# A change to a kernel

A Trainium2 kernel in raw Bass. Each change is traced through the code before it is run; then its result is given, and at the end why.

## The inputs

From the reference program:

~~~python
D_MODEL = 1024
BATCH = 1
SEQ = 1024
DEPTH = 1
CHUNK = 64
N_META = 16
Q_BLOCK = 128
NEG_INF = -1e30
RMS_EPS = 1e-6
ROPE_BASE = 10000.0
MLA_HEADS = 8
MLA_Q_LORA = 256
MLA_KV_LORA = 128
MLA_NOPE = 64
MLA_ROPE = 32
MLA_V = 64
DSA_HEADS = 8
DSA_HEAD_DIM = 64
IDX_HEADS = 8
IDX_DIM = 64
K_SEL_MAX = 256
REL_BUCKETS = 32
REL_MAX_DIST = 128
N_GROUPS = 4
EXPERTS_PER_GROUP = 8
N_EXPERTS = N_GROUPS * EXPERTS_PER_GROUP
TOP_K_EXPERTS = 2
D_EXPERT = 256
MOE_BLOCK = 128
IN_SPLITS = (
    MLA_Q_LORA,
    MLA_KV_LORA,
    MLA_ROPE,
    DSA_HEADS * DSA_HEAD_DIM,
    DSA_HEADS * DSA_HEAD_DIM,
    DSA_HEADS * DSA_HEAD_DIM,
    IDX_HEADS * IDX_DIM,
    IDX_DIM,
    IDX_HEADS,
    D_MODEL,
    D_MODEL,
)
IN_COLS = (MLA_Q_LORA + MLA_KV_LORA + MLA_ROPE + 3 * DSA_HEADS * DSA_HEAD_DIM
           + IDX_HEADS * IDX_DIM + IDX_DIM + IDX_HEADS + 2 * D_MODEL)
kernel_name = "hybrid_mla_dsa_hmoe_chunk_causal"
_drawn_inputs = setup_inputs
def setup_inputs(seed: int = 0) -> dict:
    key = jax.random.key(seed)
    ks = jax.random.split(key, 24)
    f32 = jnp.float32
    nrm = lambda k, shape, fan: jax.random.normal(k, shape, f32) * (fan ** -0.5)
    gain = lambda k, shape: 1.0 + 0.05 * jax.random.normal(k, shape, f32)
    H_A_OUT = MLA_HEADS * MLA_V
    H_B_OUT = DSA_HEADS * DSA_HEAD_DIM
    return {
        "x": jax.random.normal(ks[0], (BATCH, SEQ, D_MODEL), f32),
        "meta_tokens": jax.random.normal(ks[1], (N_META, D_MODEL), f32),
        "norm_mix_g": gain(ks[2], (DEPTH, D_MODEL)),
        "w_in": nrm(ks[3], (DEPTH, D_MODEL, IN_COLS), D_MODEL),
        "mla_cq_norm_g": gain(ks[4], (DEPTH, MLA_Q_LORA)),
        "mla_ckv_norm_g": gain(ks[5], (DEPTH, MLA_KV_LORA)),
        "w_mla_uq": nrm(ks[6], (DEPTH, MLA_Q_LORA, MLA_HEADS * (MLA_NOPE + MLA_ROPE)), MLA_Q_LORA),
        "w_mla_ukv": nrm(ks[7], (DEPTH, MLA_KV_LORA, MLA_HEADS * (MLA_NOPE + MLA_V)), MLA_KV_LORA),
        "w_branch_a": nrm(ks[8], (DEPTH, H_A_OUT, D_MODEL), H_A_OUT),
        "w_branch_b": nrm(ks[9], (DEPTH, H_B_OUT, D_MODEL), H_B_OUT),
        "w_out": nrm(ks[10], (DEPTH, D_MODEL, D_MODEL), D_MODEL),
        "rel_bias": 0.5 * jax.random.normal(ks[11], (REL_BUCKETS, DSA_HEADS), f32),
        "norm_ffn_g": gain(ks[12], (DEPTH, D_MODEL)),
        "w_router_group": nrm(ks[13], (DEPTH, D_MODEL, N_GROUPS), D_MODEL),
        "b_router_group": 0.01 * jax.random.normal(ks[14], (DEPTH, N_GROUPS), f32),
        "w_router_expert": nrm(ks[15], (DEPTH, D_MODEL, N_EXPERTS), D_MODEL),
        "b_router_expert": 0.01 * jax.random.normal(ks[16], (DEPTH, N_EXPERTS), f32),
        "w_exp_gate": nrm(ks[17], (DEPTH, N_EXPERTS, D_MODEL, D_EXPERT), D_MODEL),
        "w_exp_up": nrm(ks[18], (DEPTH, N_EXPERTS, D_MODEL, D_EXPERT), D_MODEL),
        "w_exp_down": nrm(ks[19], (DEPTH, N_EXPERTS, D_EXPERT, D_MODEL), D_EXPERT),
        "norm_final_g": gain(ks[20], (D_MODEL,)),
    }
def setup_inputs(seed=0):
    import zlib
    import numpy as np
    out = dict(_drawn_inputs(seed))
    spreads = {}
    factors = {'mla_cq_norm_g': 3.721,
     'mla_ckv_norm_g': 3.914,
     'b_router_group': 13.826,
     'b_router_expert': 13.754,
     'rel_bias': 3.605}
    for name, (base, spread) in spreads.items():
        noise = np.random.default_rng([zlib.crc32(name.encode()), seed]).standard_normal(out[name].shape)
        drawn = base * np.exp(spread * noise) if base else spread * noise
        out[name] = __import__('jax').numpy.asarray(drawn.astype(out[name].dtype))
    for name, factor in factors.items():
        out[name] = (out[name] * factor).astype(out[name].dtype)
    return out
~~~

## The kernel

This version passes the check below. Parts that the changes do not touch are left out, as marked.

~~~python
from contextlib import ExitStack
import numpy as np
import concourse.bass as bass
from concourse import mybir
ALU = mybir.AluOpType
ACT = mybir.ActivationFunctionType
AX = mybir.AxisListType
F32 = mybir.dt.float32
F32R = mybir.dt.float32r
BF16 = mybir.dt.bfloat16
I32 = mybir.dt.int32
P = 128
D = 1024
T = 1024
META = 16
L = META + T
KT = D // P
# ... lines 18 to 20 left out
QL, KVL, ROPE, NOPE, VD = 256, 128, 32, 64, 64
H = 8
# ... lines 23 to 26 left out
BUCKETS, MAXD = 32, 128
# ... lines 28 to 32 left out
REL = L + P
# ... lines 34 to 37 left out
def constants():
# ... lines 39 to 50 left out
    for at, table in ((K_COS, np.cos(ang)), (K_SIN, np.sin(ang))):
# ... lines 52 to 61 left out
    hot = np.zeros((BUCKETS, REL), np.float32)
    hot[bucket, np.arange(REL)] = 1.0
    return c, hot
def hybrid_layer(nc, a, out):
    ctx = ExitStack()
    with ctx:
        base = (nc.sbuf_base if isinstance(nc.sbuf_base, int) else nc.sbuf_base()) + 31 & ~31
        def at(name, shape, dt, off):
            return nc.alloc_sbuf_tensor_at(name, shape, dt, offset=base + off)
        in_use = []
        def sem(name):
            in_use.append(nc.alloc_semaphore(name=name))
            return in_use[-1]
        def recycle():
            with nc.Block() as blk:
                @blk.gpsimd
                def _(pool):
# ... lines 79 to 88 left out
        def dram(name, shape, dt):
            return nc.dram_tensor(name, shape, dt, kind="Internal").ap()
        ps = ctx.enter_context(nc.psum_tensor("ps", [P, 8, 512], F32))
# ... lines 92 to 97 stand in the diff
        xn2_d = dram("xn2_d", (T, D), F32)
        ys_d = dram("ys_d", (2 * T, D), F32)
# ... lines 100 to 106 left out
        R_H, R_Q, R_K, R_V = 12288, 12288 + 33280, 12288 + 33280 + 32768, 12288 + 2 * 33280 + 32768
        R_M = R_V + 18432
        R_S = R_M + 9472
        R_W = R_S + 18944
        R_X = R_W + 33280
# ... lines 112 to 144 left out
        KTa = at("KTa", [P, H, L], F32, R_K)
# ... lines 146 to 153 left out
        hot = at("hot", [BUCKETS, REL], F32, R_S + 12288)
        rb32 = at("rb32", [BUCKETS, H], F32, R_S + 16960)
        wiT = at("wiT", [P, L], F32, R_M)
        relf = at("relf", [H, REL], F32, R_M + 4160)
# ... lines 158 to 163 left out
        kw_raw, kw_rest = (at(nm, [P, KT, 72], dt, R_I + 41088) for nm, dt in (("kw_raw", F32), ("kw_rest", F32R)))
        kw_lead = at("kw_lead", [P, KT, 72], F32R, R_I + 41088 + 2304)
        g_raw, g_rest, g_lead = ([at(f"g_{nm}{k}", [P, KT, 256], dt, R_W + 16384 * k + off) for k in range(2)]
                                 for nm, dt, off in (("raw", F32, 0), ("rest", F32R, 0), ("lead", F32R, 8192)))
# ... lines 168 to 170 left out
        lr_raw, lr_rest = (at(nm, [P, KT, LR], dt, R_I + 12480) for nm, dt in (("lr_raw", F32), ("lr_rest", F32R)))
        lr_lead = at("lr_lead", [P, KT, LR], F32R, R_I + 12480 + 13312)
        cqT = at("cqT", [P, 2, T], F32, R_X)
        ckvT = at("ckvT", [P, L], F32, R_X + 8192)
        krT = at("krT", [P, L], F32, R_X + 12352)
        lrn = [at(f"lrn{k}", [P, LR], F32, R_X + 16512 + 1664 * k) for k in range(2)]
        rtmp = at("rtmp", [P, 4, H, 16], F32, R_OT)
# ... lines 178 to 184 stand in the diff
        KH = [at(f"KH{k}", [P, L], F32R, R_H + 16640 + 4160 * k) for k in range(2)]
        KL = [at(f"KL{k}", [P, L], F32R, R_H + 16640 + 8320 + 4160 * k) for k in range(2)]
# ... lines 187 to 195 left out
        scale_a = float((NOPE + ROPE) ** -0.5)
# ... lines 197 to 218 left out
        item_of = {item: q for q, item in enumerate(items)}
# ... lines 220 to 225 left out
        def chunks(w):
            edge = 0 if w <= 512 else w // 2 if w <= 1024 else (w - 512) // 2
            cuts = [0] + list(range(edge, w, 512)) * (edge > 0) + [w]
# ... lines 229 to 238 stand in the diff
            sem, ["s_kww", "s_kwh", "s_kwl", "s_wh", "s_wl", "s_lrw", "s_lrh", "s_lrl"])
        s_ij, s_ie, s_il, s_wp, s_wi, s_lg, s_re, s_sc = map(
            sem, ["s_ij", "s_ie", "s_il", "s_wp", "s_wi", "s_lg", "s_re", "s_sc"])
        s_gj, s_ge, s_tk, s_fl, s_uw = map(sem, ["s_gj", "s_ge", "s_tk", "s_fl", "s_uw"])
        s_gds = [sem(f"s_gd{k}") for k in range(4)]
        s_lsq, s_lv, s_lrs, s_lsc, s_lc, s_ln, s_kz = map(
            sem, ["s_lsq", "s_lv", "s_lrs", "s_lsc", "s_lc", "s_ln", "s_kz"])
        s_qp, s_qn, s_qc, s_qt, s_qea, s_qed, s_kv, s_kva, s_kvd, s_h0, s_h1 = map(
            sem, ["s_qp", "s_qn", "s_qc", "s_qt", "s_qea", "s_qed", "s_kv", "s_kva", "s_kvd", "s_h0", "s_h1"])
# ... lines 248 to 250 left out
        def search(dve, done, k, turns):
            per = nsel + 4
            with dve.Fori(0, turns) as it:
                dve.wait_ge(done, it * per + k)
                for i in range(first, NB):
                    count(dve, i, candf[:, i:i + 1], ALU.is_ge).then_inc(done, 1)
                dve.wait_ge(done, it * per + (k + nsel))
                dve.tensor_scalar(rej[:, first:NB], cnt[:, first:NB], KSEL - 0.5, bitf[:, 0:1],
                                  ALU.is_lt, ALU.mult).then_inc(done, 1)
                dve.wait_ge(done, it * per + (k + nsel + 1))
                dve.tensor_scalar(bitf[:, :], bitf[:, :], 0.5, None, ALU.mult).then_inc(done, 1)
                dve.wait_ge(done, it * per + (k + nsel + 2))
                dve.tensor_copy(biti[:, :], bitf[:, :]).then_inc(done, 1)
                dve.wait_ge(done, it * per + (k + nsel + 3))
                dve.scalar_tensor_tensor(cand[:, first:NB], cand[:, first:NB], biti[:, 0:1],
                                         rej[:, first:NB], ALU.bitwise_xor,
                                         ALU.bitwise_xor).then_inc(done, 1)
            k += turns * per
            dve.wait_ge(done, k)
            return k
        with block() as blk:
            @blk.sync
            def _(sp):
                def rows_in(b):
                    if b >= 4:
                        sp.wait_ge(s_xn, b - 3)
                    src = a["x"][0, P * b:P * (b + 1), :] if b < NB else a["meta_tokens"]
                    sp.dma_start(xb[b % 4][0:rows[b], :], src).then_inc(s_xs[b % 4], 16)
# ... lines 279 to 293 stand in the diff
                    rows_in(b)
                with nc.allow_non_contiguous_dma("index key weights, 288 bytes a row"):
                    sp.dma_start(kw_raw[:, :, :], w_in[:, :, C_KI:C_KI + 72]).then_inc(s_kww, 16)
                sp.dma_start(gcq[:, :], a["mla_cq_norm_g"][0].rearrange("(k p) -> p k", p=P),
# ... lines 298 to 305 stand in the diff
                for n, (kind, p, t, (lo, hi)) in enumerate(jobs):
# ... lines 307 to 313 left out
                    elif kind == "q":
                        dst, src = qb_d[2 * (p - 12) + t, :, lo - META:hi - META], src[:, 0:hi - lo]
                    elif kind == "k":
# ... lines 317 to 320 left out
                    if n == last_job[p]:
                        if p + 2 < NP:
                            piece_in(p + 2)
# ... lines 324 to 330 stand in the diff
                def transposes(b):
                    r = rows[b]
                    pe.wait_ge(s_xn, b + 1)
                    for half in range(2):
                        n = 2 * b + half
                        if n >= 4:
                            pe.wait_ge(s_hl, n - 3)
                        for k in range(4):
                            c = P * (4 * half + k)
                            mm = pe.transpose(ps[:, n % 4, P * k:P * k + r], xn[b % 2][0:r, c:c + P],
                                              ident[0:r, 0:r])
                        mm.then_inc(s_tr, 1)
                def three(dst, x, y, k):
# ... lines 344 to 350 stand in the diff
                    if n >= 4:
                        pe.wait_ge(s_il, 2 * (n - 3))
                    if kind == "q":
                        pe.wait_ge(s_wl, p + 1)
                        rows_out, (lo, hi) = P, halves[part]
                        wl, wr_, c = g_lead[p], g_rest[p], slice(P * t, P * (t + 1))
                    else:
                        pe.wait_ge(s_kwl, 1)
                        rows_out, (lo, hi) = 72, thirds[part]
                        wl, wr_, c = kw_lead, kw_rest, slice(0, 72)
                    pe.wait_ge(s_hl, 18 if kind == "k" else 8 * (part + 1))
# ... lines 362 to 368 stand in the diff
                    if 0 in ks:
                        if n == first_job[p]:
                            pe.wait_ge(s_wl, p + 1)
# ... lines 372 to 377 left out
                    w_lead, w_rest = (w[p % 2] for w in (g_lead, g_rest))
                    for k in ks:
                        rows_h = (hHi[:, k, lo:hi], hLo[:, k, lo:hi])
                        if kind == "v":
                            mm = three(ps[0:hi - lo, bank, 0:256], rows_h, (w_lead[:, k, :], w_rest[:, k, :]), k)
                        else:
                            c = slice(P * t, P * (t + 1))
                            mm = three(ps[:, bank, 0:hi - lo], (w_lead[:, k, c], w_rest[:, k, c]), rows_h, k)
                    if KT - 1 in ks:
                        mm.then_inc(s_gj, 1)
                def latents(q, b):
# ... lines 389 to 391 left out
                    for k in range(KT):
# ... lines 393 to 395 left out
                def latent_rows(q, b):
                    r, bank = rows[b], item_bank(q)
                    pe.wait_ge(s_ge, q - 7)
                    pe.wait_ge(s_ln, b + 1)
# ... lines 400 to 420 stand in the diff
                    mm = pe.transpose(ps[:, 7, H * b:H * (b + 1)], wiT[64:72, cols[b]:cols[b] + P],
                                      ident[64:72, 64:72])
                mm.then_inc(s_wp, 1)
                for n, (i, h) in enumerate(steps):
# ... lines 425 to 427 left out
                    for part, keys in enumerate((KiHi, KiLo)):
                        for lo, hi in chunks(WID[i])[1]:
                            mm = pe.matmul(flat[:, o + lo:o + hi], Qi2[:, h, P * i:P * (i + 1)],
                                           keys[:, lo:hi], start=(part == 0), stop=(part == 1))
                    mm.then_inc(s_lg, 1)
                    if n % 2 == 1:
                        q, k = divmod(n // 2, KT)
                        job(q, q, [k])
                pe.wait_ge(s_re, NSTEP)
                for q in range(EARLY, NI):
                    kind, n = items[q]
                    if kind == "job":
                        job(q, n, range(KT))
                    elif kind == "lr":
# ... lines 442 to 444 left out
                def q_transposes(b):
# ... lines 446 to 449 left out
                    for h in range(H):
                        mm = pe.transpose(ps[0:QKD, 2 * (b % 2) + h // 4, P * (h % 4):P * (h % 4 + 1)],
# ... lines 452 to 458 stand in the diff
                    o = (4 + 2 * (b % 2)) * 512
                    for c, n in ((0, 512), (512, 256)):
                        for k in range(2):
                            mm = pe.matmul(flat[:, o + c:o + c + n], cqT[:, k, P * b:P * (b + 1)],
                                           wuq[:, k, c:c + n], start=(k == 0), stop=(k == 1))
                    mm.then_inc(s_qp, 1)
# ... lines 465 to 485 stand in the diff
                dve.wait_ge(s_qt, b + 1)
# ... lines 487 to 501 stand in the diff
            def _(act):
                def lead(p):
                    act.wait_ge(s_gws[p % 2], 16 * (p // 2 + 1))
                    if p >= 2:
                        act.wait_ge(s_wl, p - 1)
                    act.copy(g_lead[p % 2][:, :, :], g_raw[p % 2][:, :, :]).then_inc(s_wh, 1)
                def rows_lead(b):
                    r = rows[b]
                    for half in range(2):
                        n = 2 * b + half
                        act.wait_ge(s_tr, n + 1)
                        src = ps[:, n % 4, :].rearrange("p (k n) -> p k n", k=4)[:, :, 0:r]
                        act.copy(hHi[:, 4 * half:4 * half + 4, cols[b]:cols[b] + r], src).then_inc(s_hh, 1)
                def idx_out(n):
                    kind, p, t, part = idx_jobs[n]
                    act.wait_ge(s_ij, n + 1)
                    bank = ps[:, 4 + n % 4, :]
                    if kind == "q":
                        for u in range(2):
                            act.copy(Qi2[64 * u:64 * (u + 1), 4 * p + 2 * t + u, 512 * part:512 * (part + 1)],
                                     bank[64 * u:64 * (u + 1), :]).then_inc(s_ie, 1)
                    else:
                        lo, hi = thirds[part]
                        act.copy(wiT[64:72, lo:hi], bank[64:72, 0:hi - lo]).then_inc(s_wp, 1)
                        for u in range(2):
                            act.copy(KiHi[64 * u:64 * (u + 1), lo:hi], bank[0:64, 0:hi - lo]).then_inc(s_ie, 1)
                def job_out(q, n):
# ... lines 529 to 537 left out
                    elif kind == "k":
                        act.copy(dst, src).then_inc(s_ge, 1)
                    else:
                        act.copy(stage[n % 4][0:hi - lo, 0:256], ps[0:hi - lo, item_bank(q), 0:256]).then_inc(s_ge, 1)
                    if n == first_job[p] + 1 and 3 <= p < NP - 1:
                        lead(p + 1)
                def latents_out(q, b):
                    r = rows[b]
                    bank = ps[0:r, item_bank(q), :]
# ... lines 547 to 549 left out
                    act.copy(lrn[b % 2][0:r, :], bank[:, 0:LR]).then_inc(s_lsq, 1)
# ... lines 551 to 555 left out
                    else:
                        act.copy(ss[0:r, 2 * b:2 * b + 1], con[0:r, 0:1]).then_inc(s_lsq, 1)
# ... lines 558 to 562 left out
                def latent_rows_out(q, b):
                    r, bank = rows[b], ps[:, item_bank(q), :]
                    act.wait_ge(s_gj, q + 1)
                    if b < NB:
                        for k in range(2):
                            act.activation(cqT[:, k, P * b:P * (b + 1)], bank[:, P * k:P * (k + 1)], ACT.Copy,
                                           scale=gcq[:, k:k + 1]).then_inc(s_lc, 1)
                    act.activation(ckvT[:, cols[b]:cols[b] + r], bank[:, 256:256 + r], ACT.Copy,
                                   scale=gckv[:, 0:1]).then_inc(s_lc, 1)
                    act.copy(krT[NOPE:QKD, cols[b]:cols[b] + r], bank[NOPE:QKD, 384:384 + r]).then_inc(s_ge, 1)
                for b in range(9):
                    act.wait_ge(s_xs[b % 4], 16 * (b // 4 + 1))
                    if b:
# ... lines 576 to 605 stand in the diff
                act.wait_ge(s_sc, NSTEP)
                for q in range(EARLY, NI):
                    kind, n = items[q]
                    if kind == "job":
                        job_out(q, n)
                        if n == EARLY + 1:
                            act.wait_ge(s_lrw, 16)
                            act.copy(lr_lead[:, :, :], lr_raw[:, :, :]).then_inc(s_lrh, 1)
                    elif kind == "lr":
# ... lines 615 to 618 left out
                for k in range(2):
                    act.copy(KH[k][NOPE:QKD, :], krT[NOPE:QKD, :]).then_inc(s_h0, 1)
                for b in range(NB):
                    act.wait_ge(s_qt, b + 1)
                    src = ps[0:QKD, 2 * (b % 2), :].rearrange("p (h n) -> p h n", h=4)
                    act.mul(QTa[0:QKD, 0:4, P * b:P * (b + 1)], src, scale_a).then_inc(s_qea, 1)
# ... lines 625 to 638 stand in the diff
                def rest(p):
                    pool.wait_ge(s_wh, p + 1)
                    pool.tensor_tensor(g_rest[p % 2][:, :, :], g_raw[p % 2][:, :, :],
                                       g_lead[p % 2][:, :, :].bitcast(F32), ALU.subtract).then_inc(s_wl, 1)
# ... lines 643 to 648 left out
                def latents_norm(b):
                    r, x = rows[b], lrn[b % 2]
                    pool.wait_ge(s_lsq, 3 * (b + 1))
                    for k, n in enumerate((QL, KVL)):
# ... lines 653 to 677 left out
                pool.memset(nhalf[:, :], -0.5).then_inc(s_nh, 1)
                for k in range(2):
                    link(pool.memset(krx[k][:, 0:NOPE], 0.0))
                pool.wait_ge(s_nh, 1)
                for b in range(9):
                    r = rows[b]
                    pool.wait_ge(s_sq, b + 1)
                    pool.tensor_scalar(var[0:r, b:b + 1], ss[0:r, b:b + 1], 1.0 / D, EPS,
                                       ALU.mult, ALU.add).then_inc(s_var, 1)
# ... lines 687 to 701 stand in the diff
                at_job = {b: jobs[LATE + b][1] for b in range(9)}
                p = 5
                for b in range(9):
                    while p < NP and p <= at_job[b] + 1:
                        rest(p)
                        p += 1
                    latents_norm(b)
                while p < NP:
                    rest(p)
                    p += 1
            @blk.vector
            def _(dve):
                def rows_rest(b):
                    r = rows[b]
                    for half in range(2):
                        n = 2 * b + half
                        dve.wait_ge(s_hh, n + 1)
                        src = ps[:, n % 4, :].rearrange("p (k n) -> p k n", k=4)[:, :, 0:r]
# ... lines 720 to 725 stand in the diff
                    if b >= 2:
                        dve.wait_ge(s_tr, 2 * (b - 1))
# ... lines 728 to 735 stand in the diff
                dve.tensor_copy(dmaskb[:, :], con[:, K_DM:K_DM + 64]).then_inc(s_cb, 1)
                dve.tensor_copy(upperb[:, :], con[:, K_U:K_U + P]).then_inc(s_cb, 1)
                dve.memset(onesb[:, :], 1.0).then_inc(s_cb, 1)
                for n, (kind, p, t, part) in enumerate(idx_jobs):
                    bank = ps[:, 4 + n % 4, :]
                    dve.wait_ge(s_ie, 2 * (n + 1))
                    if kind == "q":
                        for u in range(2):
                            c, j = slice(512 * part, 512 * (part + 1)), 4 * p + 2 * t + u
                            lead = Qi2[64 * u:64 * (u + 1), j, c].bitcast(F32)
                            dve.tensor_tensor(Qi2[64 * (1 - u):64 * (2 - u), j, c],
                                              bank[64 * u:64 * (u + 1), :], lead, ALU.subtract).then_inc(s_il, 1)
                    else:
                        lo, hi = thirds[part]
# ... lines 750 to 755 stand in the diff
                dve.wait_ge(s_wi, 1)
# ... lines 757 to 762 stand in the diff
                        dve.tensor_scalar(dst, rt[n % 4][:, 0:WID[i]], w, None, ALU.mult).then_inc(s_sc, 1)
                    else:
# ... lines 765 to 768 left out
                for i in range(NB):
                    dve.memset(score[0:64, OFF[i + 1] - 64:OFF[i + 1]], NEG).then_inc(s_sc, 1)
# ... lines 771 to 777 stand in the diff
                dve.wait_ge(s_tk, k)
                dve.tensor_scalar(rej[:, first:NB], cnt[:, first:NB], KSEL - 0.5, -1.0, ALU.is_lt,
# ... lines 780 to 831 left out
                for k in range(2):
                    dve.tensor_tensor(KL[k][NOPE:QKD, :], krT[NOPE:QKD, :], KH[k][NOPE:QKD, :].bitcast(F32),
                                      ALU.subtract).then_inc(s_h1, 1)
                for b in range(NB):
# ... lines 836 to 839 left out
                    q = flat[:, o:o + H * QKD].rearrange("p (h c) -> p h c", h=H)
                    link(dve.tensor_copy(qtok[b % 2][:, :, 0:NOPE], q[:, :, 0:NOPE]))
                    c = cosv[:, b, :].unsqueeze(1).to_broadcast([P, H, 16])
                    s = sinv[:, b, :].unsqueeze(1).to_broadcast([P, H, 16])
# ... lines 844 to 849 left out
                        q_out(dve, b - 1)
# ... lines 851 to 863 stand in the diff
        VS = [at(f"VS{k}", [P, 9, 2 * VD], F32R, R_W + 16384 + 7168 + 4608 * k) for k in range(2)]
        px_lo = [at(f"px{i}", [P, P * (i + 2)], F32, R_W + 16384 + 512 * ((0, 2, 5, 9)[i])) for i in range(4)]
        px_hi = [[at(f"px{nm}{i}", [P, P * (i + 2)], F32, home + 512 * (0, 6, 13, 21)[i - 4]) for i in range(4, NB)]
                 for nm, home in (("a", R_S), ("b", R_H))]
# ... lines 868 to 871 left out
        otmp = [at(f"otmp{k}", [P, 4, VD], F32, R_S + 16384 + 1024 * k) for k in range(2)]
        OaT = at("OaT", [P, 4, T], F32, R_W)
# ... lines 874 to 881 left out
        def load_branch_weights(sp, piece, done):
            for br, name in enumerate(("w_branch_a", "w_branch_b")):
                sp.dma_start(wbr[piece % 2][:, br, :, :], a[name][0].rearrange("(k p) c -> p k c", p=P)
                             [:, :, 256 * piece:256 * (piece + 1)]).then_inc(done, 16)
        s_qr, s_kr, s_vd, s_tb = ([sem(f"s_{nm}{k}") for k in range(2)] for nm in ("qr", "kr", "vd", "tb"))
        s_wb = sem("s_wb")
# ... lines 888 to 929 left out
        (s_qk, s_mx, s_ml, s_ex, s_t, s_ld, s_rs, s_pv, s_ot, s_qa, s_rc, s_om, s_oe, s_z, s_vz, s_hl, s_hr, s_vl,
         s_vr) = map(sem, ["s_qk", "s_mx", "s_ml", "s_ex", "s_t", "s_ld", "s_rs", "s_pv", "s_ot", "s_qa", "s_rc",
                           "s_om", "s_oe", "s_z", "s_vz", "s_hs", "s_hr", "s_vl", "s_vr"])
        with block() as blk:
            @blk.sync
            def _(sp):
# ... lines 936 to 962 left out
            def _(pe):
                def qk(g):
# ... lines 965 to 977 left out
                    _, parts = chunks(w)
# ... lines 979 to 998 left out
                def turn(k):
# ... lines 1000 to 1015 left out
                    bank = bank_of(k)
# ... lines 1017 to 1046 left out
            def _(act):
# ... lines 1048 to 1060 left out
                for k in range(len(turns)):
                    kind, s, t = turns[k]
                    if kind == "p":
# ... lines 1064 to 1067 left out
                        act.copy(pH[n % RING][:, lo:512], bank_of(k)[:, lo:512]).then_inc(s_ld, 1)
                    elif kind == "o":
                        act.wait_ge(s_t, k + 1)
                        to, j = (ObT, s // 4 - 4) if sparse(s) else (OaT, s // 4)
                        act.copy(to[:, j, 512 * (s % 2):512 * (s % 2 + 1)], bank_of(k)).then_inc(s_oe, 1)
                    for before in pv_after[k]:
                        done = turns[before][1]
# ... lines 1075 to 1077 left out
                        if done >= 2:
                            act.wait_ge(s_t, turn_of[("q", done - 2, 0)] + 1)
                        act.copy(oT[done % 2][:, :], ps[:, 7, :]).then_inc(s_ot, 1)
# ... lines 1081 to 1083 left out
            def _(dve):
# ... lines 1085 to 1116 left out
                for k in range(len(turns)):
                    kind, s, t = turns[k]
                    if kind == "p":
# ... lines 1120 to 1127 left out
                        dve.tensor_tensor(pL[n % RING][:, lo:512], bank_of(k)[:, lo:512],
                                          pH[n % RING][:, lo:512].bitcast(F32), ALU.subtract).then_inc(s_rs, 1)
# ... lines 1130 to 1138 left out
            def _(pool):
# ... lines 1140 to 1150 left out
                def values(hh):
# ... lines 1152 to 1159 left out
                    pool.tensor_copy(to[:, 0:8, 0:VD], raw[:, 0:8, :]).then_inc(s_vl, 1)
                    pool.tensor_copy(to[0:META, 8, 0:VD], raw[0:META, 8, :]).then_inc(s_vl, 1)
                    pool.wait_ge(s_vl, 2 * (hh + 1))
                    pool.tensor_tensor(to[:, 0:8, VD:2 * VD], raw[:, 0:8, :], to[:, 0:8, 0:VD].bitcast(F32),
                                       ALU.subtract).then_inc(s_vr, 1)
                    pool.tensor_tensor(to[0:META, 8, VD:2 * VD], raw[0:META, 8, :], to[0:META, 8, 0:VD].bitcast(F32),
                                       ALU.subtract).then_inc(s_vr, 1)
                def queries(hh):
                    k = hh % 2
                    if hh < H:
                        pool.tensor_copy(q_lead[k][0:QKD, :], QTa[0:QKD, hh, :]).then_inc(s_hl, 1)
                        pool.wait_ge(s_hl, 2 * hh - 1)
                        pool.tensor_tensor(q_rest[k][0:QKD, :], QTa[0:QKD, hh, :], q_lead[k][0:QKD, :].bitcast(F32),
                                           ALU.subtract).then_inc(s_hr, 1)
                    else:
                        pool.wait_ge(s_qr[k], 32 * ((hh - H) // 2 + 1))
                        pool.tensor_copy(QS[k][:, :], QR[k][:, :]).then_inc(s_hl, 1)
                        pool.wait_ge(s_hl, 2 * hh - 1)
                        pool.tensor_tensor(QS[k][64:128, :], QR[k][64:128, :], QS[k][64:128, :].bitcast(F32),
                                           ALU.subtract).then_inc(s_hr, 1)
                        pool.wait_ge(s_hr, 2 * hh - 1)
                def keys(hh):
# ... lines 1182 to 1187 left out
                    pool.tensor_copy(KH[k][0:rows_k, :], raw).then_inc(s_hl, 1)
                    pool.wait_ge(s_hl, 2 * hh)
                    pool.tensor_tensor(KL[k][0:rows_k, :], raw, KH[k][0:rows_k, :].bitcast(F32),
                                       ALU.subtract).then_inc(s_hr, 1)
# ... lines 1192 to 1209 left out
        with block() as blk:
            @blk.gpsimd
            def _(pool):
# ... lines 1213 to 1218 left out
        s_ow, s_ol = sem("s_ow"), sem("s_ol")
        def wo_leading(act, n):
            half, lo, hi = wo_part[n]
            act.copy(wo_lead[n][:, :, :], wo[half][:, :, lo:hi]).then_inc(s_ow, 1)
        def wo_remainder(dve, n):
            half, lo, hi = wo_part[n]
            dve.wait_ge(s_ow, n + 1)
            dve.tensor_tensor(wo_rest[half][:, :, lo:hi], wo[half][:, :, lo:hi],
                              wo_lead[n][:, :, :].bitcast(F32), ALU.subtract).then_inc(s_ol, 1)
# ... lines 1228 to 1242 left out
        s_yh, s_yl = sem("s_yh"), sem("s_yl")
        x2 = [at(f"x2{k}", [P, D], F32, R_W + 4096 * k) for k in range(2)]
        x2T = [at(f"x2T{k}", [P, KT, P], F32, R_W + 8192 + 4096 * k) for k in range(2)]
        s_wo, s_gt, s_bp, s_y1, s_y2, s_y3, s_bw, s_bh, s_bl, s_oh, s_ol2 = map(
            sem, ["s_wo", "s_gt", "s_bp", "s_y1", "s_y2", "s_y3", "s_bw", "s_bh", "s_bl", "s_oh", "s_ol2"])
        s_gts = [s_gt, sem("s_gt1")]
        s_gf, s_wr, s_xr, s_op, s_h1, s_s2, s_v2, s_r2, s_x2, s_xo, s_t2, s_t2a, s_t2d, s_rp, s_rl, s_rb = map(
            sem, ["s_gf", "s_wr", "s_xr", "s_op", "s_h1", "s_s2", "s_v2", "s_r2", "s_x2", "s_xo", "s_t2",
                  "s_t2a", "s_t2d", "s_rp", "s_rl", "s_rb"])
        s_xrs, s_xos = [s_xr, sem("s_xr1")], [s_xo, sem("s_xo1")]
        JOBS = 16
        with block() as blk:
            @blk.sync
            def _(sp):
                for n in range(JOBS):
# ... lines 1258 to 1263 left out
                    if n == 1:
# ... lines 1265 to 1272 left out
                        sp.dma_start(rbias[:, 0:4], a["b_router_group"].to_broadcast([P, 4])).then_inc(s_rb, 16)
                        sp.dma_start(rbias[:, 4:36], a["b_router_expert"].to_broadcast([P, NE])).then_inc(s_rb, 16)
# ... lines 1275 to 1279 left out
                sp.dma_start(gffn[:, :], a["norm_ffn_g"].to_broadcast([P, D])).then_inc(s_gf, 16)
# ... lines 1281 to 1291 left out
            def _(pe):
# ... lines 1293 to 1356 left out
            def _(act):
# ... lines 1358 to 1364 left out
                def rows_lead(br, part, k):
                    c = slice(512 * part, 512 * (part + 1))
                    act.copy(o_lead[br][:, k:k + 2, c], (OaT, ObT)[br][:, k:k + 2, c]).then_inc(s_oh, 1)
# ... lines 1368 to 1404 left out
            def _(dve):
# ... lines 1406 to 1481 left out
            def _(pool):
# ... lines 1483 to 1517 left out
def moe_tables(nc, at, sem, block, ps, con, rl, upperb, onesb, R_H, wts):
# ... lines 1519 to 1546 left out
    over = t("r_over", NE, 7)
# ... lines 1548 to 1558 left out
    tokf, hi, emp, tok2 = (t(f"r_tok{k}", NBLK) for k in range(4))
# ... lines 1560 to 1571 left out
    with block() as blk:
        @blk.sync
        def _(sp):
# ... lines 1575 to 1578 left out
        def _(act):
# ... lines 1580 to 1584 left out
        def _(pe):
# ... lines 1586 to 1601 left out
        def _(dve):
# ... lines 1603 to 1742 left out
def experts(nc, a, at, sem, block, ps, flat, con, h1, nhalf, tabs, xn2_d, ys_d, out, R_H, R_K, ss, var, rstd,
# ... lines 1744 to 1754 left out
    wk = [at(f"wk{k}", [P, 1], F32, R_H + 896 + 32 * k) for k in range(2)]
# ... lines 1756 to 1762 left out
    S = {n: sem(n) for n in names}
    G = [sem(f"m_g{u}") for u in range(U)]
    ST = [S["m_st"], sem("m_st1")]
    with block() as blk:
        @blk.sync
        def _(sp):
# ... lines 1769 to 1783 left out
        def _(pool):
# ... lines 1785 to 1863 left out
        def _(pe):
# ... lines 1865 to 1882 left out
        def _(act):
            def lead(n, turn_n, u, part, first):
                if part == 0:
                    act.wait_ge(WG[u], turn_n * 32 + 32)
                if not first:
                    act.wait_ge(S["m_gp"], n * 4 + (part - 3))
                act.copy(w_lead[part][:, :, :, :], wgu[u][:, :, 2 * part:2 * part + 2, :]).then_inc(S["m_wl"], 1)
# ... lines 1890 to 1932 left out
        def _(dve):
            def rest(n, u, part):
                dve.wait_ge(S["m_wl"], n * 4 + (part + 1))
                dve.tensor_tensor(w_rest[u][:, :, 2 * part:2 * part + 2, :], wgu[u][:, :, 2 * part:2 * part + 2, :],
                                  w_lead[part][:, :, :, :].bitcast(F32), ALU.subtract).then_inc(S["m_wr"], 1)
# ... lines 1938 to 2008 left out
def overflow(nc, a, at, sem, block, ps, ident, xs, ye, xsT, sg, hm, hmT, tk, dk, wk, wts,
# ... lines 2010 to 2014 left out
    S = {n: sem(n) for n in names}
# ... lines 2016 to 2019 left out
    with block() as blk:
        @blk.sync
        def _(sp):
# ... lines 2023 to 2029 left out
        def _(pool):
# ... lines 2031 to 2050 left out
        def _(pe):
# ... lines 2052 to 2077 left out
        def _(act):
# ... lines 2079 to 2083 left out
        def _(dve):
# ... lines 2085 to 2101 left out
def final(nc, a, at, sem, block, h1, nhalf, ys_d, out, R_K, R_H, ss, var, rstd):
# ... lines 2103 to 2107 left out
    s_g, s_a1, s_a2, s_sq, s_v, s_r, s_o = map(sem, ["f_g", "f_a1", "f_a2", "f_sq", "f_v", "f_r", "f_o"])
    s_ls = [sem(f"f_l{b}") for b in range(NB)]
    s_sts = [sem(f"f_st{k}") for k in range(4)]
    with block() as blk:
        @blk.sync
        def _(sp):
# ... lines 2114 to 2121 left out
        def _(act):
# ... lines 2123 to 2132 left out
        def _(pool):
# ... lines 2134 to 2139 left out
        def _(dve):
# ... lines 2141 to 2159 left out
def kernel(**inputs):
# ... lines 2161 to 2163 left out
    con, hot = constants()
# ... lines 2165 to 2172 left out
~~~

## The check

Each version is built for the chip and then run in the instruction-level simulator with its race detector on. The run must end, and the outputs must be finite and agree with the reference within bounds. A version can fail by a data race, a semaphore race, a deadlock, NaN or inf, wrong values, a read of memory that it has not written, or a refusal by the build. The simulator fills memory that was never written with NaN and refuses most reads of bytes that still belong to an earlier tile.

## Change 1, to the kernel above

~~~diff
--- before.py
+++ after.py
@@ -92,6 +92,7 @@
         flat = ps[:, :, :].rearrange("p b n -> p (b n)")
         gates_d = dram("gates_d", (2 * KT, P, T), F32)
         rel_d = dram("rel_d", (H, P, REL), F32)
+        rel_s = dram("rel_s", (H, REL), F32)
         qb_d = dram("qb_d", (4, P, T), F32)
         kb_d = dram("kb_d", (4, P, L), F32)
         vb_d = dram("vb_d", (L, H * HD), F32)
@@ -178,7 +179,7 @@
         lrj = at("lrj", [P, QL], F32, R_OT + 2048)
         krx = [at(f"krx{k}", [P, 96], F32, R_OT + 3072 + 384 * k) for k in range(2)]
         wuq = at("wuq", [P, 2, H * QKD], F32, R_W)
-        wukv = at("wukv", [P, H * 128], F32, R_W + 6144)
+        wuk, wuv = (at(nm, [P, H * 64], F32, R_W + 6144 + off) for nm, off in (("wuk", 0), ("wuv", 2048)))
         qtok = [at(f"qtok{k}", [P, H, QKD], F32, R_W + 10240 + 3072 * k) for k in range(2)]
         q_lead = [at(f"q_lead{k}", [P, T], F32R, R_H + 4096 * k) for k in range(2)]
         q_rest = [at(f"q_rest{k}", [P, T], F32R, R_H + 8192 + 4096 * k) for k in range(2)]
@@ -229,10 +230,12 @@
             return (512 - edge) % 512, list(zip(cuts, cuts[1:]))
         def step_at(n):
             return (1024 * (n % 3) if n < WIDE else 1536 * (n % 2)) + chunks(WID[steps[n][0]])[0]
-        kv_jobs = [("k", h, n) for h in range(H) for n in range(3)] + [("v", t, 0) for t in range(9)]
+        kv_jobs = [("k", h, n) for h in range(0, H, 2) for n in range(3)] + [("v", t, 0) for t in range(9)]
+        def copies(u, n):
+            return sum(kind == "k" or m % 2 == u for m, (kind, _, _) in enumerate(kv_jobs[:n + 1]))
         (s_con, s_gain, s_gb, s_sq, s_nh, s_var, s_rstd, s_xn, s_tr, s_hh, s_hl, s_cb, s_rel, s_relp, s_relc,
-         s_reld) = map(sem, ["s_con", "s_gain", "s_gb", "s_sq", "s_nh", "s_var", "s_rstd", "s_xn", "s_tr", "s_hh",
-                             "s_hl", "s_cb", "s_rel", "s_relp", "s_relc", "s_reld"])
+         s_rels, s_reld) = map(sem, ["s_con", "s_gain", "s_gb", "s_sq", "s_nh", "s_var", "s_rstd", "s_xn", "s_tr", "s_hh",
+                             "s_hl", "s_cb", "s_rel", "s_relp", "s_relc", "s_rels", "s_reld"])
         s_xs = [sem(f"s_x{k}") for k in range(4)]
         s_gws = [sem(f"s_gw{k}") for k in range(2)]
         s_kww, s_kwh, s_kwl, s_wh, s_wl, s_lrw, s_lrh, s_lrl = map(
@@ -279,15 +282,15 @@
                 def piece_in(p):
                     c = piece_col[p]
                     sp.dma_start(g_raw[p % 2][:, :, :], w_in[:, :, c:c + 256]).then_inc(s_gws[p % 2], 16)
+                sp.dma_start(rb32[:, :], a["rel_bias"]).then_inc(s_rel, 16)
+                sp.dma_start(hot[:, :], a["hot"]).then_inc(s_rel, 16)
                 rows_in(0)
                 sp.dma_start(gmixb[:, :], a["norm_mix_g"].to_broadcast([P, D])).then_inc(s_gb, 16)
                 sp.dma_start(con[:, :], a["const"]).then_inc(s_con, 16)
                 rows_in(1)
                 rows_in(2)
+                rows_in(3)
                 piece_in(0)
-                rows_in(3)
-                sp.dma_start(rb32[:, :], a["rel_bias"]).then_inc(s_rel, 16)
-                sp.dma_start(hot[:, :], a["hot"]).then_inc(s_rel, 16)
                 rows_in(4)
                 piece_in(1)
                 for b in range(5, 9):
@@ -298,8 +301,6 @@
                              allow_slow_non_contiguous=True).then_inc(s_gain, 16)
                 sp.dma_start(gckv[:, :], a["mla_ckv_norm_g"][0].rearrange("(k p) -> p k", p=P),
                              allow_slow_non_contiguous=True).then_inc(s_gain, 16)
-                sp.wait_ge(s_relc, 1)
-                sp.dma_start(rel_d, relf[:, :].unsqueeze(1).to_broadcast([H, P, REL])).then_inc(s_reld, 16)
                 for p in range(2):
                     sp.wait_ge(s_ij, 6 + 2 * p)
                     piece_in(p + 2)
@@ -324,7 +325,10 @@
                         elif p == NP - 2:
                             sp.dma_start(wuq[:, :, :], a["w_mla_uq"][0].rearrange("(k p) c -> p k c", p=P)
                                          ).then_inc(s_uw, 16)
-                            sp.dma_start(wukv[:, :], a["w_mla_ukv"][0]).then_inc(s_uw, 16)
+                            ukv = a["w_mla_ukv"][0].rearrange("c (h n) -> c h n", h=H)
+                            for k, w in enumerate((wuk, wuv)):
+                                sp.dma_start(w[:, :].rearrange("p (h n) -> p h n", h=H),
+                                             ukv[:, :, 64 * k:64 * (k + 1)]).then_inc(s_uw, 16)
                 sp.wait_ge(s_reld, 16)
             @blk.tensor
             def _(pe):
@@ -344,7 +348,7 @@
                     pe.matmul(dst, x[0], y[0], start=(k == 0), stop=False)
                     pe.matmul(dst, x[0], y[1], start=False, stop=False)
                     return pe.matmul(dst, x[1], y[0], start=False, stop=(k == KT - 1))
-                def idx_job(n):
+                def idx_job(n, rows_between):
                     kind, p, t, part = idx_jobs[n]
                     if n < 3:
                         pe.wait_ge(s_relc, 1)
@@ -362,7 +366,10 @@
                     for k in range(KT):
                         mm = three(ps[0:rows_out, 4 + n % 4, 0:hi - lo], (wl[:, k, c], wr_[:, k, c]),
                                    (hHi[:, k, lo:hi], hLo[:, k, lo:hi]), k)
-                    mm.then_inc(s_ij, 1)
+                        if k == KT - 1:
+                            mm.then_inc(s_ij, 1)
+                        if k in rows_between:
+                            transposes(rows_between[k])
                 def job(q, n, ks):
                     kind, p, t, (lo, hi) = jobs[n]
                     bank = item_bank(q)
@@ -400,21 +407,16 @@
                     for k in range(0 if b < NB else 2, 3):
                         pe.transpose(ps[:, bank, P * k:P * k + r], lrn[b % 2][0:r, P * k:P * (k + 1)], ident[0:r, 0:r])
                     pe.transpose(ps[0:96, bank, 384:384 + r], krx[b % 2][0:r, :], ident[0:r, 0:r]).then_inc(s_gj, 1)
+                pe.wait_ge(s_rel, 32)
+                for c in range(0, REL, 512):
+                    n = min(512, REL - c)
+                    pe.matmul(flat[0:H, 4 * 512 + c:4 * 512 + c + n], rb32[:, :], hot[:, c:c + n],
+                              start=True, stop=True).then_inc(s_relp, 1)
                 pe.wait_ge(s_con, 16)
                 for b in range(4):
                     transposes(b)
-                    if b == 2:
-                        pe.wait_ge(s_rel, 32)
-                        for c in range(0, REL, 512):
-                            n = min(512, REL - c)
-                            pe.matmul(flat[0:H, 4 * 512 + c:4 * 512 + c + n], rb32[:, :], hot[:, c:c + n],
-                                      start=True, stop=True).then_inc(s_relp, 1)
                 for n in range(len(idx_jobs)):
-                    idx_job(n)
-                    if n < 4:
-                        transposes(4 + n)
-                    if n == 3:
-                        transposes(8)
+                    idx_job(n, {3: 4 + 2 * n, 7: 5 + 2 * n} if n < 2 else {3: 8} if n == 2 else {})
                 pe.wait_ge(s_il, 22)
                 pe.wait_ge(s_wp, 3)
                 for b in range(NB):
@@ -452,7 +454,7 @@
                                           qtok[b % 2][:, h, :], ident)
                     mm.then_inc(s_qt, 1)
                 pe.wait_ge(s_ge, NI)
-                pe.wait_ge(s_uw, 32)
+                pe.wait_ge(s_uw, 48)
                 for b in range(NB):
                     if b >= 2:
                         pe.wait_ge(s_qn, b - 1)
@@ -465,21 +467,18 @@
                     if b >= 1:
                         q_transposes(b - 1)
                 q_transposes(NB - 1)
-                wk = wukv[:, :].rearrange("p (h c) -> p h c", h=H)
                 for n, (kind, i, part) in enumerate(kv_jobs):
                     if n >= 4:
-                        if n % 2 == 0:
-                            pe.wait_ge(s_kva, n // 2 - 1)
-                        else:
-                            pe.wait_ge(s_kvd, n // 2 - 1)
+                        pe.wait_ge(s_kva, copies(0, n - 4))
+                        pe.wait_ge(s_kvd, copies(1, n - 4))
                     bank = ps[:, 4 + n % 4, :]
                     if kind == "k":
                         lo, hi = THIRD[part]
-                        mm = pe.matmul(bank[0:NOPE, 0:hi - lo], wk[:, i, 0:NOPE], ckvT[:, lo:hi],
+                        mm = pe.matmul(bank[:, 0:hi - lo], wuk[:, 64 * i:64 * (i + 2)], ckvT[:, lo:hi],
                                        start=True, stop=True)
                     else:
                         r = min(P, L - P * i)
-                        mm = pe.matmul(bank[0:r, :], ckvT[:, P * i:P * i + r], wk[:, :, NOPE:NOPE + VD],
+                        mm = pe.matmul(bank[0:r, :], ckvT[:, P * i:P * i + r], wuv[:, :],
                                        start=True, stop=True)
                     mm.then_inc(s_kv, 1)
             def q_out(dve, b):
@@ -487,15 +486,13 @@
                 src = ps[0:QKD, 2 * (b % 2) + 1, :].rearrange("p (h n) -> p h n", h=4)
                 dve.tensor_scalar(QTa[0:QKD, 4:8, P * b:P * (b + 1)], src, scale_a, None,
                                   ALU.mult).then_inc(s_qed, 1)
-            def kv_copy(eng, n, done):
+            def kv_copy(copy, u, n, done):
                 kind, i, part = kv_jobs[n]
-                eng.wait_ge(s_kv, n + 1)
                 bank = ps[:, 4 + n % 4, :]
-                copy = eng.copy if n % 2 == 0 else eng.tensor_copy
                 if kind == "k":
                     lo, hi = THIRD[part]
-                    copy(KTa[0:NOPE, i, lo:hi], bank[0:NOPE, 0:hi - lo]).then_inc(done, 1)
-                else:
+                    copy(KTa[0:NOPE, i + u, lo:hi], bank[NOPE * u:NOPE * (u + 1), 0:hi - lo]).then_inc(done, 1)
+                elif n % 2 == u:
                     r = min(P, L - P * i)
                     copy(Va[0:r, i, :], bank[0:r, :]).then_inc(done, 1)
             @blk.scalar
@@ -576,30 +573,33 @@
                         act.wait_ge(s_sq, b)
                     act.activation(sqj[0:rows[b], :], xb[b % 4][0:rows[b], :], ACT.Square,
                                    accum_out=ss[0:rows[b], b:b + 1]).then_inc(s_sq, 1)
-                    if b >= 1:
-                        rows_lead(b - 1)
-                    if b == 2:
-                        lead(0)
-                    if b == 3:
+                    if b == 0:
                         act.wait_ge(s_relp, 3)
                         act.copy(relf[:, :], flat[0:H, 4 * 512:4 * 512 + REL]).then_inc(s_relc, 1)
-                    if b == 5:
+                        act.wait_ge(s_relc, 1)
+                        act.dma_start(rel_s, relf[:, :]).then_inc(s_rels, 16)
+                    else:
+                        rows_lead(b - 1)
+                    if b == 3:
+                        lead(0)
+                    if b == 6:
                         lead(1)
                 rows_lead(8)
                 act.wait_ge(s_kww, 16)
                 act.copy(kw_lead[:, :, :], kw_raw[:, :, :]).then_inc(s_kwh, 1)
                 for n in range(len(idx_jobs)):
                     idx_out(n)
-                    if n == 7:
-                        lead(2)
-                    if n == 9:
-                        lead(3)
+                lead(2)
+                act.wait_ge(s_rels, 16)
+                act.dma_start(rel_d, rel_s.unsqueeze(1).to_broadcast([H, P, REL])).then_inc(s_reld, 16)
                 for n, (i, h) in enumerate(steps):
                     act.wait_ge(s_lg, n + 1)
                     if n >= 4:
                         act.wait_ge(s_sc, n - 3)
                     o = step_at(n)
                     act.activation(rt[n % 4][:, 0:WID[i]], flat[:, o:o + WID[i]], ACT.Relu).then_inc(s_re, 1)
+                    if n == 12:
+                        lead(3)
                     if n % 16 == 15:
                         job_out(n // 16, n // 16)
                 act.wait_ge(s_gain, 32)
@@ -625,14 +625,14 @@
                 act.wait_ge(s_fl, DONE_FL)
                 for k in range(4):
                     act.wait_ge(s_gds[k], 16 * len(range(k, len(jobs), 4)))
-                for n in range(0, len(kv_jobs), 2):
-                    kv_copy(act, n, s_kva)
-                    if n == 4:
+                for n in range(len(kv_jobs)):
+                    act.wait_ge(s_kv, n + 1)
+                    kv_copy(act.copy, 0, n, s_kva)
+                    if n == 2:
                         act.wait_ge(s_qea, NB)
                         act.copy(q_lead[0][0:QKD, :], QTa[0:QKD, 0, :]).then_inc(s_h0, 1)
-                    if n == 8:
-                        act.wait_ge(s_kva, 2)
-                        act.wait_ge(s_kvd, 1)
+                    if n == 4:
+                        act.wait_ge(s_kva, 3)
                         act.copy(KH[0][0:NOPE, :], KTa[0:NOPE, 0, :]).then_inc(s_h0, 1)
             @blk.gpsimd
             def _(pool):
@@ -687,15 +687,10 @@
                     pool.wait_ge(s_var, b + 1)
                     pool.tensor_tensor(rstd[0:r, b:b + 1], var[0:r, b:b + 1], nhalf[0:r, b:b + 1],
                                        ALU.pow).then_inc(s_rstd, 1)
-                    if b == 3:
-                        rest(0)
-                    if b == 6:
-                        rest(1)
                 pool.wait_ge(s_kwh, 1)
                 pool.tensor_tensor(kw_rest[:, :, :], kw_raw[:, :, :], kw_lead[:, :, :].bitcast(F32),
                                    ALU.subtract).then_inc(s_kwl, 1)
-                for p in range(2, 5):
-                    rest(p)
+                rest(4)
                 pool.wait_ge(s_lrh, 1)
                 pool.tensor_tensor(lr_rest[:, :, :], lr_raw[:, :, :], lr_lead[:, :, :].bitcast(F32),
                                    ALU.subtract).then_inc(s_lrl, 1)
@@ -720,6 +715,10 @@
                         own = (slice(4 * half, 4 * half + 4), slice(cols[b], cols[b] + r))
                         dve.tensor_tensor(hLo[:, own[0], own[1]], src, hHi[:, own[0], own[1]].bitcast(F32),
                                           ALU.subtract).then_inc(s_hl, 1)
+                def rest(p):
+                    dve.wait_ge(s_wh, p + 1)
+                    dve.tensor_tensor(g_rest[p % 2][:, :, :], g_raw[p % 2][:, :, :],
+                                      g_lead[p % 2][:, :, :].bitcast(F32), ALU.subtract).then_inc(s_wl, 1)
                 dve.wait_ge(s_gb, 16)
                 for b in range(9):
                     dve.wait_ge(s_rstd, b + 1)
@@ -728,8 +727,12 @@
                     r = rows[b]
                     dve.scalar_tensor_tensor(xn[b % 2][0:r, :], xb[b % 4][0:r, :], rstd[0:r, b:b + 1],
                                              gmixb[0:r, :], ALU.mult, ALU.mult).then_inc(s_xn, 1)
+                    if b == 7:
+                        rest(1)
                     if b >= 1:
                         rows_rest(b - 1)
+                    if b == 4:
+                        rest(0)
                 rows_rest(8)
                 dve.wait_ge(s_con, 16)
                 dve.tensor_copy(identb[:, :], ident).then_inc(s_cb, 1)
@@ -750,6 +753,7 @@
                         for u in range(2):
                             dve.tensor_tensor(KiLo[64 * u:64 * (u + 1), lo:hi], bank[0:64, 0:hi - lo],
                                               KiHi[0:64, lo:hi].bitcast(F32), ALU.subtract).then_inc(s_il, 1)
+                rest(2)
                 dve.wait_ge(s_wp, 4)
                 dve.tensor_scalar(wi[:, :], ps[:, 7, 0:H * NB], float(H ** -0.5 * HD ** -0.5), None,
                                   ALU.mult).then_inc(s_wi, 1)
@@ -757,6 +761,8 @@
                 dve.wait_ge(s_relc, 1)
                 for n, (i, h) in enumerate(steps):
                     dve.wait_ge(s_re, n + 1)
+                    if n == 16:
+                        rest(3)
                     dst = score[:, OFF[i]:OFF[i + 1]]
                     w = wi[:, H * i + h:H * i + h + 1]
                     if h == 0:
@@ -771,7 +777,7 @@
                 dve.memset(bitf[:, :], float(1 << 30)).then_inc(s_tk, 1)
                 dve.memset(biti[:, :], 1 << 30).then_inc(s_tk, 1)
                 dve.wait_ge(s_sc, NSTEP + NB)
-                dve.wait_ge(s_reld, 16)
+                dve.wait_ge(s_rels, 16)
                 for i in range(first, NB):
                     count(dve, i, 0.0, ALU.is_ge).then_inc(s_tk, 1)
                 k = 2 + nsel
@@ -851,13 +857,14 @@
                 q_out(dve, NB - 1)
                 for k in range(4):
                     dve.wait_ge(s_gds[k], 16 * len(range(k, len(jobs), 4)))
-                for n in range(1, len(kv_jobs), 2):
-                    kv_copy(dve, n, s_kvd)
-                    if n == 7:
+                for n in range(len(kv_jobs)):
+                    dve.wait_ge(s_kv, n + 1)
+                    kv_copy(dve.tensor_copy, 1, n, s_kvd)
+                    if n == 4:
                         dve.wait_ge(s_h0, 3)
                         dve.tensor_tensor(q_rest[0][0:QKD, :], QTa[0:QKD, 0, :], q_lead[0][0:QKD, :].bitcast(F32),
                                           ALU.subtract).then_inc(s_h1, 1)
-                    if n == 13:
+                    if n == 7:
                         dve.wait_ge(s_h0, 4)
                         dve.tensor_tensor(KL[0][0:NOPE, :], KTa[0:NOPE, 0, :], KH[0][0:NOPE, :].bitcast(F32),
                                           ALU.subtract).then_inc(s_h1, 1)
~~~

### Trace

1. The diff, hunk by hunk.
 - DRAM `rel_s` (8 x 1168) is new.
 - `wukv` splits into `wuk` and `wuv` at R_W+6144 and R_W+8192.
 - `kv_jobs` takes head pairs; `copies` and semaphore `s_rels` are new.
 - SP loads `rb32` and `hot` first and `piece_in(0)` after `rows_in(3)`; its `rel_d` DMA goes.
 - Two strided loads bring `s_uw` to 48.
 - `idx_job` carries transposes inside its k loop, and the rel matmuls lead PE's stream.
 - PE's kv waits and operands change.
 - `kv_copy` splits by partition half.
 - ACT copies `relf` at b=0, sends `rel_s` and later `rel_d`, and moves `lead(0..3)`.
 - Pool keeps `rest(4)` onward; DVE takes `rest(0..3)`.
 - DVE waits `s_rels` in place of `s_reld`; the first `q_rest` and `KL` move.

2. Space. `wuk` is 8*64*4 = 2048 bytes, 6144 to 8192; `wuv` ends at 10240, where `qtok0` starts. Together they cover exactly the old `wukv`.

3. Rel path. PE waits `s_rel` 32, then writes 512, 512 and 144 columns to banks 4, 5 and 6, raising `s_relp` to 3. ACT at b=0 waits 3 and copies to `relf`; it waits `s_relc` 1 on its own copy before the DMA reads it. Could PE overwrite the banks early? `if n < 3: pe.wait_ge(s_relc, 1)` covers banks 4 to 6, and the transposes use banks 0 to 3. The matmuls read only `rb32` and `hot`, so preceding `s_con` is harmless.

4. Is `rel_s` complete before it is read? The Trainium skill's DMA page says two DMAs on one queue are unordered and only the full completion count orders them. `act.wait_ge(s_rels, 16)` stands before the `rel_d` DMA. DVE's `s_rels` 16 means `relf` has been fully read, which is what overwriting that SBUF needs. SP still ends on `s_reld` 16, so `rel_d` is complete at block end. The source broadcasts 8 rows 128 times; the destination names each element once.

5. Startup progress. `idx_jobs` is built in unseen lines; the old `transposes(4+n)` placement, 22 `s_il` increments and SP's waits at 6 and 8 fit four part-0 jobs, four part-1 jobs, then three k jobs. Job 0 needs `s_hl` 8 and `s_wl` 1. DVE at b=4 does `xn(4)` (`s_tr` 6), `rows_rest(3)` (`s_hh` 8, from ACT b=4), then `rest(0)` (`s_wh` 1, from ACT b=3). ACT's `lead(0)` needs piece 0, which SP sends before `rows_in(4)`. All of this needs only transposes 0 to 3.

6. Inside job 0, transposes(4) needs `s_xn` 5 and `s_hl` 6; transposes(5) needs `s_xn` 6 and `s_hl` 8. `xn(5)` needs `s_tr` 8, already reached. In job 1, transposes(6) needs `s_xn` 7 and `s_hl` 10; `rows_rest(4)` runs at DVE b=5. Transposes(7) needs `s_xn` 8 and `s_hl` 12: `xn(7)` needs `s_tr` 12, given by transposes(5), and precedes `rest(1)`; `rows_rest(5)` was at b=6. ACT reaches the b=7 square after `rows_lead(5)` and `lead(1)`, neither needing job 1.

7. Job 2 waits `s_wl` 2. `lead(1)` is at ACT b=6 and `rest(1)` at DVE b=7, both ahead of anything needing transposes(8). That transpose needs `s_hl` 14, from `rows_rest(6)` at b=7, and `s_xn` 9, from b=8 with `s_tr` 14. No cycle appears.

8. Transposes inside an open accumulation group: does one clear the group's bits? The group is in bank 4+n%4, the transposes in banks 0 to 3. The PSUM page of the Trainium skill limits the clearing to the accessed bank, so the partial sum survives. `s_ij` is attached at k=7 before the transposes.

9. `s_wl` is now raised by DVE and Pool. Could `rest(4)` land before `rest(3)`? Pool waits `s_wh` 5, from `lead(4)`, reached in `job_out` for `first_job[3] + 1`. The first piece-3 job waited `s_wl` 4, so the job one later cannot be finished before `rest(3)`. The increments are ordered.

10. `lead(2)` after the idx outputs: `s_gws[0]` 32 implies `s_ij` 6, so PE has finished with `g_lead[0]`. `rest(2)` follows on DVE before `wi`, and PE's step 1 job needs `s_wl` 3. `lead(3)` at step 12 waits `s_gws[1]` 32; `rest(3)` at DVE n=16 needs `s_re` 17, hence `s_lg` 17, issued before PE's step 17 job. Even if piece 3 began at that job, it would proceed.

11. kv jobs: 4 pairs x 3 = 12 k jobs, 9 v jobs at 12 to 20. For n=4, both waits are 1. For n=12, both are 9. For n=16, `copies(0,12)` = 13 and `copies(1,12)` = 12; job 12 is even, so only ACT reads its bank. For n=20, job 16 gives 15 and 14. Each bank is free before reuse, and no target exceeds the increments made.

12. Values. `wuk[:, 64*i:64*(i+2)]` with i = 0, 2, 4, 6 gives 128 columns: head i on partitions 0-63, head i+1 on 64-127. DVE moves the upper half to partitions 0-63; start partition 64 in and 0 out matches the shift already used for `Qi2`. `wuv` flattens as h*64+n, the order of the old strided view. PE waits `s_uw` 48 for 16*3.

13. ACT and DVE now read one bank together. Is that a collision? ACT reads quadrants 0-1, DVE quadrants 2-3. The PSUM page says different quadrants of one bank run clean, and no read overlaps a PE write by step 11. V jobs have one reader.

14. Early head-0 work. ACT at n=4 waits `s_kva` 3: its own three thirds of head 0, now all written by ACT. `q_lead[0]` at n=2 makes `s_h0` 3 after `s_qea` NB. DVE at n=4 waits 3 and at n=7 waits 4; the latter follows ACT's head-0 writes through ACT's wait. ACT needs nothing later from DVE, and PE's n=8 needs job 4's copies only.

15. DVE now writes `KTa` thirds ACT used to write. Both engines wait `s_gds` for all staged DMAs, and `s_kv` 1 means PE's prior `hHi`/`hLo` reads are over. ACT alone shows `s_fl`; its incrementers are in omitted lines, and DVE already wrote neighbouring thirds of the same heads.

16. Weighing. No certain fault and no unordered pair was found. The riskiest new access is the shared-bank read by ACT and DVE, closed by `bank[NOPE * u:NOPE * (u + 1), ...]`, which keeps them in separate quadrants, with PE held by both `copies` waits. The residual risk is in aliases behind omitted lines. The forecast is that the version passes.

Verdict before the run: it passes the check (chance of passing: 84 in 100).

### Result

The version passed the check. It also gave the right result on a Trainium2 chip.

## Why change 1 passed

A near version failed with a data race:

~~~text
RaceCondition: Single-core race (core 0)
READ(rel_d) without proper synchronization with prior op WRITE(rel_d) that updates s_reld to 16, but this READ only waited on s_reld >= 0. Both are SDMA packets (numbered per (queue, engine) ring, over the whole run, in the order their producers registered them): prior is packets on HWDGE queue of Activation (qActDynamicHW) engines 0,1,2,3,4,5,6,7 (#1 on engine 0); current is packets on HWDGE queue of SP (qSPDynamicHW) engines 0,1,2,3,4,5,6,7,8,9,10,11,12,13,14,15 (#110 on engine 0): different DMA queues, and nothing but a waited semaphore orders packets across queues. Remedy: wait the earlier [cut]
[cut]
~~~

From that version to this one:

~~~diff
--- before.py
+++ after.py
@@ -330,4 +330,5 @@
                                 sp.dma_start(w[:, :].rearrange("p (h n) -> p h n", h=H),
                                              ukv[:, :, 64 * k:64 * (k + 1)]).then_inc(s_uw, 16)
+                sp.wait_ge(s_reld, 16)
             @blk.tensor
             def _(pe):
~~~

The fragile place is the end of the first block. `rel_d` is now written late by a DMA that ACT issues: `act.dma_start(rel_d, ...).then_inc(s_reld, 16)`. The change also replaces DVE's `dve.wait_ge(s_reld, 16)` with a wait on `s_rels`, which covers only the staging copy. Of the printed waits, the one left for the `rel_d` write is SP's unchanged `sp.wait_ge(s_reld, 16)`, after the `wuk`/`wuv` loads. SP itself later issues the read of `rel_d`, so the full count has reached SP before that read can start.

The near version differs by that one line. Its message names the pair: WRITE(rel_d) on `qActDynamicHW`, updating `s_reld` to 16, and READ(rel_d) on `qSPDynamicHW`, which waited only on `s_reld >= 0`. The deciding rule is in the message: nothing but a waited semaphore orders packets across queues. The Trainium skill's page on DMA agrees, and adds that only the full 16 means that all data has landed.

The first hop is closed too: `act.wait_ge(s_rels, 16)` stands between the write of `rel_s` and the DMA that reads it. The bank shared by the two `kv_copy` readers is kept safe by separate quadrants, and `copies` holds PE back.

The trace in hindsight. The forecast was right. Step 4 decided it: it saw `rel_d` complete through "SP still ends on `s_reld` 16", the line that the near version lacks. Step 16 ranked the shared-bank read as the riskiest access; that risk was also closed, by steps 11 and 13. Step 5 inferred the order of `idx_jobs` from counts, step 9 leaned on the omitted wait in `job_out`, and step 15 left `s_fl` and its incrementers to omitted lines. The pass settles these doubts for the simulator's checks, and the chip run gave the right result.

To carry over. When a DRAM write moves to another engine's DMA queue and a wait on its semaphore is dropped, check that a wait for the full count of that write, not of the staging copy, still orders the later read behind it.
